# A change to a kernel

A Trainium2 kernel in Tile. Each change is traced through the code before it is run; then its result is given, and at the end why.

## The inputs

From the reference program:

~~~python
D_MODEL = 2048
BATCH = 1
SEQ = 512
DEPTH = 1
DEC_BATCH = 8
DEC_SEQ = 8
PAST_LEN = 4096
PAGE_SIZE = 128
N_META = 16
D_A = 1536
LRU_BLOCK = 128
N_LRU_BLOCKS = D_A // LRU_BLOCK
CONV_A = 4
LRU_C = 8.0
D_B = 1024
N_SC_GROUPS = 8
CONV_B = 3
D_MIX = D_A + D_B
D_IN = 2 * D_A + 3 * D_B
D_FF = 3 * D_MODEL
CONV_F = 3
EPS = 1e-6
kernel_name = "hymba_rglru_shortconv_convffn_step"
_first_inputs = setup_inputs
_narrow_inputs = setup_inputs
~~~

The reference program's inputs, by name, type and shape:

~~~text
x_prompt: float32 [1, 512, 2048]
x_sample: float32 [8, 8, 2048]
state_lru_h: float32 [1, 8, 1536]
state_lru_conv: float32 [1, 8, 3, 1536]
state_sconv: float32 [1, 8, 2, 1024]
state_ffn_conv: float32 [1, 8, 2, 6144]
meta_tokens: float32 [16, 2048]
g_mix: float32 [1, 2048]
w_in: float32 [1, 2048, 6144]
conv_a_w: float32 [1, 4, 1536]
conv_a_b: float32 [1, 1536]
w_gate_a: float32 [1, 12, 128, 128]
b_gate_a: float32 [1, 1536]
w_gate_x: float32 [1, 12, 128, 128]
b_gate_x: float32 [1, 1536]
lru_lambda: float32 [1, 1536]
conv_b_w: float32 [1, 3, 1024]
g_out_a: float32 [1, 1536]
g_out_b: float32 [1, 1024]
w_o: float32 [1, 2560, 2048]
g_ffn: float32 [1, 2048]
w_up: float32 [1, 2048, 12288]
conv_f_w: float32 [1, 3, 6144]
conv_f_b: float32 [1, 6144]
w_down: float32 [1, 6144, 2048]
g_final: float32 [2048]
~~~

## The kernel

This version passes the check below.

~~~python
from contextlib import ExitStack
import concourse.bass as bass
import concourse.tile as tile
from concourse import mybir
from concourse._compat import with_exitstack
F32 = mybir.dt.float32
F32R = mybir.dt.float32r
AF = mybir.ActivationFunctionType
ALU = mybir.AluOpType
P = 128
EPS = 1e-6
NM, NP, DB, DS = 16, 512, 8, 8
T = NM + NP + DB * DS
TP = NM + NP
KD = 16
NA, NB, NF = 12, 8, 48
NFA = 32
T0 = 12
URGENT = 0
AHEAD = 5
T1 = 16
NTM = T - T0
NTF = T - T1
_CSTS = [("g_mix", KD), ("caw", NA * 4), ("cab", NA), ("bga", NA), ("bgx", NA), ("lam", NA),
         ("cbw", NB * 3), ("go", NA + NB), ("gf", KD), ("cfw", NF * 3), ("cfb", NF),
         ("gz", KD), ("sh", NA * 8), ("src", NA * 24), ("ssc", NB * 16)]
CO = {}
_o = 0
for _n, _w in _CSTS:
    CO[_n] = (_o, _w)
    _o += _w
NCST = _o
SO = {}
_o = 0
for _n, _w in [("h", NA * 9), ("rc", NA * 27), ("sc", NB * 18)]:
    SO[_n] = (_o, _w)
    _o += _w
NST = _o
WAIT_A, WAIT_B = 28, 15
SEQ = ["A", "B", "A", "A", "B"] * 4
OCH = [4, 3, 4, 4, 2, 3]
DCH = [4] * 10 + [3, 2, 3]
FIRST = 3
GATE_AT = (4, 6)
PARTS = [(0, 320), (320, 576)]
def program():
    prog = []
    blocks = []
    na = nb = 0
    for s in SEQ:
        if s == "A":
            blocks.append(("A", na))
            na += 1
        else:
            blocks.append(("B", nb))
            nb += 1
    def ft_steps(job, col, src):
        return [((src, k, col), job, k, k == KD - 1) for k in range(KD)]
    def mixer_jobs(b):
        kind, n = b
        if kind == "A":
            return [ft_steps(("xa", n), n, "w_in"), ft_steps(("ga", n), NA + n, "w_in")]
        return [ft_steps((nm, n), 2 * NA + o + n, "w_in")
                for nm, o in (("gc", NB), ("vb", 2 * NB), ("gb", 0))]
    def gate_steps(n):
        return [(("w_gate_a", n, 0), ("gr", n), 0, True), (("w_gate_x", n, 0), ("gi", n), 0, True)]
    def interleave(jobs):
        out = []
        for k in range(KD):
            for j in jobs:
                out.append(j[k])
        return out
    bounds = []
    e = 0
    for c in OCH:
        bounds.append((e, e + c))
        e += c
    nxt = 0
    def ochunk(c):
        a, z = bounds[c]
        out = []
        for f in range(KD):
            for j in range(a, z):
                kind, n = blocks[j]
                row = n if kind == "A" else NA + n
                out.append((("w_o", row, f), ("o", c, f), j, j == z - 1, j == a))
        return out
    todo = []
    for b in blocks:
        js = mixer_jobs(b)
        for j in js:
            todo.append(("ft", j))
        if b[0] == "A":
            todo.append(("g", gate_steps(b[1])))
        todo.append(("end", None))
    head = [t for t in todo if t[0] == "ft"][:FIRST]
    prog += interleave([t[1] for t in head])
    owed = []
    def put(steps):
        for n, t in enumerate(steps):
            prog.append(t)
            if owed and n in GATE_AT:
                prog.append(owed.pop(0))
    i = 0
    for kind, t in todo:
        if kind == "ft":
            if not any(t is h[1] for h in head):
                put(t)
        elif kind == "g":
            owed += t
        else:
            while nxt < len(OCH) - 2 and bounds[nxt][1] <= i:
                put(ochunk(nxt))
                nxt += 1
            i += 1
    while nxt < len(OCH):
        put(ochunk(nxt))
        nxt += 1
    bounds_f = []
    e = 0
    for c in DCH:
        bounds_f.append((e, e + c))
        e += c
    def dchunk(c, half=None):
        a, z = bounds_f[c]
        out = []
        for f in range(KD):
            for j in range(a, z):
                out.append((("w_down", j, f), ("d", c, f, half), j, j == z - 1, j == a))
        return out
    nxt = 0
    fj = []
    for n in range(NF):
        fj.append(ft_steps(("fg", n), n, "w_up"))
        fj.append(ft_steps(("fv", n), NF + n, "w_up"))
    prog += interleave(fj[:FIRST])
    fj[FIRST - 1] = None
    for i in range(FIRST, 2 * NF):
        prog += fj[i]
        if i % 2:
            while nxt < len(DCH) - 2 and bounds_f[nxt][1] <= i // 2:
                prog += dchunk(nxt)
                nxt += 1
    while nxt < len(DCH) - 1:
        prog += dchunk(nxt)
        nxt += 1
    for h in range(len(PARTS)):
        prog += dchunk(nxt, h)
    return prog
PROG = program()
SPL = 4
RAW = 2 * SPL
NLAST = KD * DCH[-1]
NBODY = len(PROG) - NLAST * len(PARTS)
def groups():
    g = [list(range(i, min(i + SPL, NBODY))) for i in range(0, NBODY, SPL)]
    e = NBODY + NLAST
    return g + [list(range(i, min(i + SPL, e))) for i in range(NBODY, e, SPL)]
GROUPS = groups()
NGB = -(-NBODY // SPL)
NU = -(-len(GROUPS) // 2)
@with_exitstack
def step_kernel(ctx: ExitStack, tc: tile.TileContext, w: bass.AP, x: bass.AP, cst: bass.AP,
                sfc: bass.AP,
                out: bass.AP, st: bass.AP, fst: bass.AP):
    nc = tc.nc
    pool = lambda n, b, **k: ctx.enter_context(tc.tile_pool(name=n, bufs=b, **k))
    one = pool("one", 1)
    raw_p = pool("raw", 2)
    spl_p = pool("spl", 6)
    ks_p = pool("ks", 5)
    wk = pool("wk", 1)
    ps_p = pool("ps", 3, space=bass.MemoryType.PSUM)
    aux_p = pool("aux", 1, space=bass.MemoryType.PSUM)
    C = one.tile([P, NCST], F32, name="C")
    S = one.tile([P, NST], F32, name="S")
    def cs(n):
        o, wd = CO[n]
        return C[:, o:o + wd]
    def cv(n, i, per=1):
        o, _ = CO[n]
        return C[:, o + i * per:o + (i + 1) * per]
    def ss(n, i, per):
        o, _ = SO[n]
        return S[:, o + i * per:o + (i + 1) * per]
    x1 = [one.tile([P, T], F32, name=f"x1_{k}") for k in range(KD)]
    ones = one.tile([P, P], F32, name="ones")
    ones_r = one.tile([P, P], F32R, name="ones_r")
    epst = one.tile([P, 1], F32, name="epst")
    rstd = one.tile([P, T], F32, name="rstd")
    sp4 = one.tile([P, NA], F32, name="sp4")
    xh, xl = [None] * KD, [None] * KD
    V, A, G = nc.vector, nc.scalar, nc.gpsimd
    def tt(o, a, b, op, e=None):
        (e or V).tensor_tensor(out=o, in0=a, in1=b, op=op)
    def stt(o, a, s, b, op0, op1):
        V.scalar_tensor_tensor(out=o, in0=a, scalar=s, in1=b, op0=op0, op1=op1)
    def ts(o, a, s1, s2, op0, op1=None):
        if op1 is None:
            V.tensor_scalar(out=o, in0=a, scalar1=s1, scalar2=None, op0=op0)
        else:
            V.tensor_scalar(out=o, in0=a, scalar1=s1, scalar2=s2, op0=op0, op1=op1)
    def act(o, a, f, **k):
        A.activation(out=o, in_=a, func=f, **k)
    M, AD, SU = ALU.mult, ALU.add, ALU.subtract
    def smp(t, o, per):
        return t[:, o:o + DB * per].rearrange("p (b s) -> p b s", b=DB)
    def sooner():
        return tc.high_priority(offset=URGENT)
    def evac(o, a, b, op):
        with sooner():
            tt(o, a, b, op)
    raws, spls = {}, {}
    state = {"raw": 0, "spl": 0}
    def load_raw():
        u = state["raw"]
        t = raw_p.tile([P, RAW, P], F32, tag="raw", name="raw")
        if u < 4:
            for h in range(2):
                nc.sync.dma_start(out=t[:, SPL * h:SPL * h + SPL], in_=w[u, :, SPL * h:SPL * h + SPL])
        else:
            nc.sync.dma_start(out=t, in_=w[u])
        raws[u] = t
        state["raw"] += 1
    def split_next():
        q = state["spl"]
        u, h = divmod(q, 2)
        while state["raw"] <= u:
            load_raw()
        n = len(GROUPS[q])
        src = raws[u][:, SPL * h:SPL * h + n]
        if h or q == len(GROUPS) - 1:
            del raws[u]
        if q < NGB:
            hi = spl_p.tile([P, SPL, P], F32R, tag="wh", name="wh")
            lo = spl_p.tile([P, SPL, P], F32R, tag="wl", name="wl")
        else:
            hi = one.tile([P, SPL, P], F32R, tag=f"xh{q - NGB}", name="lh")
            lo = one.tile([P, SPL, P], F32R, tag=f"xl{q - NGB}", name="ll")
        with sooner():
            if q == 0:
                V.tensor_copy(out=hi[:, 0:n], in_=src)
            else:
                act(hi[:, 0:n], src, AF.Copy)
            tt(lo[:, 0:n], src, hi[:, 0:n].bitcast(F32), SU)
        spls[q] = (hi, lo)
        state["spl"] += 1
    def weight(i, ahead):
        if i >= NBODY:
            q, o = divmod((i - NBODY) % NLAST, SPL)
            q += NGB
        else:
            q, o = divmod(i, SPL)
        while state["spl"] <= min(q + ahead, len(GROUPS) - 1):
            split_next()
        for p in [p for p in spls if p < min(q, NGB)]:
            del spls[p]
        hi, lo = spls[q]
        return hi[:, o, :], lo[:, o, :]
    def load_x(k):
        nc.scalar.dma_start(out=x1[k], in_=x[:, k, :])
    def split_x(k, c0, g):
        n = T - c0
        xh[k] = one.tile([P, T], F32R, tag=f"xh{k}", name=f"xh{k}")
        xl[k] = one.tile([P, T], F32R, tag=f"xl{k}", name=f"xl{k}")
        s = cv(g, k)
        act(xh[k][:, 0:n], x1[k][:, c0:T], AF.Copy, scale=s)
        stt(xl[k][:, 0:n], x1[k][:, c0:T], s, xh[k][:, 0:n].bitcast(F32), M, SU)
    ssq = {}
    def square_x(k, c0):
        n = T - c0
        e = k % 2
        if k < 2:
            ssq[e] = wk.tile([P, 620], F32, tag=("w9", "w6")[e], name="ssq", bufs=1)
            act(ssq[e][:, 0:n], x1[k][:, c0:T], AF.Square)
        else:
            sq = wk.tile([P, T], F32, tag="sq", name="sq", bufs=2)
            act(sq[:, 0:n], x1[k][:, c0:T], AF.Square)
            tt(ssq[e][:, 0:n], ssq[e][:, 0:n], sq[:, 0:n], AD, V if e else G)
        if k == KD - 1:
            tt(ssq[0][:, 0:n], ssq[0][:, 0:n], ssq[1][:, 0:n], AD)
    def col_sums(src, n):
        a = aux_p.tile([P, 2, 512], F32, tag="aux", name="aux")
        m = n // 2
        for h in range(2):
            nc.tensor.matmul(a[:, h, 0:m], ones, src[:, h * m:(h + 1) * m], start=True, stop=True)
        return a[:, :, 0:m]
    def row_norm(n):
        a = col_sums(ssq[0][:, 0:n], n)
        m = n // 2
        d = rstd[:, 0:n]
        v = wk.tile([P, T], F32, tag="sq", name="v", bufs=2)[:, 0:n]
        e = wk.tile([P, T], F32, tag="sq", name="e", bufs=2)[:, 0:n]
        ts(v.rearrange("p (h m) -> p h m", h=2), a, 1.0 / (KD * P), EPS, M, AD)
        V.reciprocal(out=d, in_=v)
        act(d, d, AF.Sqrt)
        tt(e, d, d, M)
        tt(e, e, v, M)
        ts(e, e, -0.5, 1.5, M, AD)
        tt(d, d, e, M)
    def decay():
        sm = lambda n: one.tile([P, NA], F32, tag=n, name=n)
        y, e, s, s2, p = sm("dy"), sm("de"), sm("dsx"), sm("ds2"), sm("dp")
        lam = cs("lam")
        ts(y, lam, -1.0, None, M)
        tt(y, lam, y, ALU.max)
        act(e, y, AF.Tanh, scale=1.0 / 32)
        ts(s, e, 1.0, None, AD)
        V.reciprocal(out=s, in_=s)
        ts(e, e, -1.0, 1.0, M, AD)
        tt(e, e, s, M)
        for _ in range(4):
            tt(e, e, e, M)
        ts(s, e, 2.0, None, AD)
        V.reciprocal(out=s, in_=s)
        tt(s, s, e, M)
        tt(s2, s, s, M)
        ts(p, s2, 1.0 / 15, 1.0 / 13, M, AD)
        for j in (11, 9, 7, 5, 3, 1):
            tt(p, p, s2, M)
            ts(p, p, 1.0 / j, None, AD)
        tt(p, p, s, M)
        ts(y, lam, -1.0, 0.0, M, ALU.max)
        ts(y, y, 4.0, None, M)
        stt(sp4, p, 8.0, y, M, AD)
    live = {}
    ks = {}
    def prompt_even(ps, n):
        return ps[:, :, 0:n // 2]
    later = []
    def defer(n, fn):
        later.append([n, fn])
    def group_norm(y, j, g, wait):
        y = y[:, 0:NTM]
        m = NTM // 2
        sq = wk.tile([P, T], F32, tag="sq", name="sq", bufs=2)[:, 0:NTM]
        sh = wk.tile([P, 620], F32R, tag="w4", name="sh", bufs=1)[:, 0:NTM]
        sl = wk.tile([P, 620], F32R, tag="w5", name="sl", bufs=1)[:, 0:NTM]
        act(sq, y, AF.Square)
        act(sh, sq, AF.Copy)
        tt(sl, sq, sh.bitcast(F32), SU, G)
        def rest():
            a = aux_p.tile([P, 2, 512], F32, tag="aux", name="aux")
            for r in (sh, sl):
                for h in range(2):
                    nc.tensor.matmul(a[:, h, 0:m], ones_r, r[:, h * m:(h + 1) * m],
                                     start=r is sh, stop=r is sl)
            act(sq.rearrange("p (h m) -> p h m", h=2), a[:, :, 0:m], AF.Sqrt, scale=1.0 / P,
                bias=epst)
            V.reciprocal(out=sq, in_=sq)
            stt(y, y, cv("go", g), sq, M, M)
            hi = ks_p.tile([P, NTM], F32R, tag="kh", name="kh")
            lo = ks_p.tile([P, NTM], F32R, tag="kl", name="kl")
            act(hi, y, AF.Copy)
            tt(lo, y, hi.bitcast(F32), SU, G)
            ks[j] = (hi, lo)
        defer(wait, rest)
    XW = 3 + TP + DB * 11
    CW = TP + DB * 11
    fa = ia = fb = ib = None
    def done_xa(n, ps):
        xg = wk.tile([P, 620], F32, tag="w0", name="xg", bufs=1)
        G.memset(xg[:, 0:3], 0.0)
        G.tensor_copy(out=smp(xg, 531, 11)[:, :, 0:3],
                      in_=cv("src", n, 24).rearrange("p (b s) -> p b s", b=DB))
        evac(xg[:, 3:531].rearrange("p (h m) -> p h m", h=2), ps[:, :, 0:264],
           rstd[:, 0:TP].rearrange("p (h m) -> p h m", h=2), M)
        evac(smp(xg, 531, 11)[:, :, 3:11], ps[:, 1, 264:328].rearrange("p (b s) -> p b s", b=DB),
           smp(rstd, TP, 8), M)
        xc = wk.tile([P, 620], F32, tag="w1", name="xc", bufs=1)
        o = xc[:, 0:CW]
        ts(o, xg[:, 0:CW], cv("caw", 4 * n), cv("cab", n), M, AD)
        for k in range(1, 4):
            stt(o, xg[:, k:k + CW], cv("caw", 4 * n + k), o, M, AD)
        s = ss("rc", n, 27)
        G.tensor_copy(out=s[:, 0:3], in_=xg[:, 528:531])
        G.tensor_copy(out=s[:, 3:27].rearrange("p (b s) -> p b s", b=DB),
                      in_=smp(xg, 531, 11)[:, :, 8:11])
        ch = wk.tile([P, 620], F32R, tag="w2", name="ch", bufs=1)
        cl = wk.tile([P, 620], F32R, tag="w3", name="cl", bufs=1)
        act(ch[:, 0:CW], o, AF.Copy)
        tt(cl[:, 0:CW], o, ch[:, 0:CW].bitcast(F32), SU)
        live["xc", n] = (xc, ch, cl)
    def done_gr(n, ps):
        r = wk.tile([P, 620], F32, tag="w4", name="r", bufs=1)
        act(r[:, 0:CW].rearrange("p (h m) -> p h m", h=2), ps[:, :, 0:CW // 2], AF.Sigmoid,
            bias=cv("bga", n))
        act(r[:, 0:CW], r[:, 0:CW], AF.Tanh, scale=sp4[:, n:n + 1])
        live["t", n] = r
    def done_gi(n, ps):
        xc, _, _ = live.pop(("xc", n))
        t = live.pop(("t", n))[:, 0:CW]
        i = wk.tile([P, 620], F32, tag="w5", name="i", bufs=1)[:, 0:CW]
        act(i.rearrange("p (h m) -> p h m", h=2), ps[:, :, 0:CW // 2], AF.Sigmoid,
            bias=cv("bgx", n))
        q = wk.tile([P, 620], F32, tag="w6", name="q", bufs=1)[:, 0:CW]
        act(q, t, AF.Sqrt, scale=4.0)
        tt(i, i, xc[:, 0:CW], M, G)
        ts(t, t, 1.0, None, AD)
        V.reciprocal(out=t, in_=t)
        tt(q, q, t, M)
        tt(i, i, q, M)
        ts(t, t, 2.0, -1.0, M, AD)
        G.memset(smp(t, TP, 11)[:, :, 0:3], 0.0)
        G.memset(smp(i, TP, 11)[:, :, 0:2], 0.0)
        G.tensor_copy(out=smp(i, TP, 11)[:, :, 2:3],
                      in_=cv("sh", n, 8).rearrange("p (b s) -> p b s", b=DB))
        h = q
        V.tensor_tensor_scan(out=h, data0=t, data1=i, initial=0.0, op0=M, op1=AD)
        s = ss("h", n, 9)
        G.tensor_copy(out=s[:, 0:1], in_=h[:, TP - 1:TP])
        G.tensor_copy(out=s[:, 1:9].rearrange("p (b s) -> p b s", b=DB),
                      in_=smp(h, TP, 11)[:, :, 10:11])
        live["h", n] = h
        finish_a(n)
    def done_ga(n, ps):
        g = wk.tile([P, 620], F32, tag="w7", name="g", bufs=2)
        evac(g[:, 0:NTM].rearrange("p (h m) -> p h m", h=2), ps[:, :, 0:NTM // 2],
           rstd[:, T0:T].rearrange("p (h m) -> p h m", h=2), M)
        act(g[:, 0:NTM], g[:, 0:NTM], AF.Gelu_apprx_tanh)
        live["g", n] = g
        finish_a(n)
    def finish_a(n):
        if ("h", n) not in live or ("g", n) not in live:
            return
        h, g = live.pop(("h", n)), live.pop(("g", n))
        m = TP - T0
        tt(g[:, 0:m], g[:, 0:m], h[:, T0:TP], M, G)
        tt(smp(g, m, 8), smp(g, m, 8), smp(h, TP, 11)[:, :, 3:11], M, G)
        group_norm(g, SEQI["A", n], n, WAIT_A)
    MP = TP - T0
    def done_gc(n, ps):
        c = wk.tile([P, 620], F32, tag="w8", name="c", bufs=1)
        evac(c[:, 0:MP].rearrange("p (h m) -> p h m", h=2), ps[:, :, 0:MP // 2],
           rstd[:, T0:TP].rearrange("p (h m) -> p h m", h=2), M)
        evac(c[:, MP:NTM], ps[:, 1, MP // 2:MP // 2 + 64], rstd[:, TP:T], M)
        tt(c[:, 0:NTM], c[:, 0:NTM], rstd[:, T0:T], M, G)
        live["c", n] = c
    def done_vb(n, ps):
        c = live.pop(("c", n))
        u = wk.tile([P, 620], F32, tag="w9", name="u", bufs=1)
        G.memset(u[:, 0:2], 0.0)
        G.tensor_copy(out=smp(u, 2 + MP, 10)[:, :, 0:2],
                      in_=cv("ssc", n, 16).rearrange("p (b s) -> p b s", b=DB))
        evac(u[:, 2:2 + MP].rearrange("p (h m) -> p h m", h=2), ps[:, :, 0:MP // 2],
           c[:, 0:MP].rearrange("p (h m) -> p h m", h=2), M)
        evac(smp(u, 2 + MP, 10)[:, :, 2:10],
           ps[:, 1, MP // 2:MP // 2 + 64].rearrange("p (b s) -> p b s", b=DB), smp(c, MP, 8), M)
        o = c[:, 0:MP + 80]
        ts(o, u[:, 0:MP + 80], cv("cbw", 3 * n), None, M)
        for k in (1, 2):
            stt(o, u[:, k:k + MP + 80], cv("cbw", 3 * n + k), o, M, AD)
        s = ss("sc", n, 18)
        G.tensor_copy(out=s[:, 0:2], in_=u[:, MP:MP + 2])
        G.tensor_copy(out=s[:, 2:18].rearrange("p (b s) -> p b s", b=DB),
                      in_=smp(u, 2 + MP, 10)[:, :, 8:10])
        live["uc", n] = c
    def done_gb(n, ps):
        c = live.pop(("uc", n))
        y = wk.tile([P, 620], F32, tag="w7", name="y", bufs=2)
        evac(y[:, 0:NTM].rearrange("p (h m) -> p h m", h=2), ps[:, :, 0:NTM // 2],
           rstd[:, T0:T].rearrange("p (h m) -> p h m", h=2), M)
        tt(y[:, 0:MP], y[:, 0:MP], c[:, 0:MP], M)
        tt(smp(y, MP, 8), smp(y, MP, 8), smp(c, MP, 10)[:, :, 2:10], M)
        group_norm(y, SEQI["B", n], NA + n, WAIT_B)
    def done_o(c, f, ps):
        v = x1[f][:, T0:T].rearrange("p (h m) -> p h m", h=2)
        evac(v, ps[:, :, 0:NTM // 2], v, AD)
        if c == len(OCH) - 1:
            for k in ([f - 1] if f else []) + ([f] if f == KD - 1 else []):
                split_x(k, T0, "gf")
                square_x(k, T0)
            if f == KD - 1:
                defer(9, lambda: row_norm(NTM))
    def part(a, b, n, per):
        a, n = (a, n) if n < NFA else (b, n - NFA)
        return a[:, per * n:per * n + per]
    def done_fg(n, ps):
        b = wk.tile([P, 620], F32, tag="w0" if n % 2 else "w1", name="fb", bufs=1)
        G.tensor_copy(out=smp(b, MP, 10)[:, :, 0:2],
                      in_=part(ia, ib, n, 16).rearrange("p (b s) -> p b s", b=DB))
        evac(b[:, 0:MP].rearrange("p (h m) -> p h m", h=2), ps[:, :, 0:MP // 2],
           rstd[:, 0:MP].rearrange("p (h m) -> p h m", h=2), M)
        evac(smp(b, MP, 10)[:, :, 2:10],
           ps[:, 1, MP // 2:MP // 2 + 64].rearrange("p (b s) -> p b s", b=DB), smp(rstd, MP, 8), M)
        o = wk.tile([P, 620], F32, tag="w4" if n % 2 else "w5", name="fo", bufs=1)[:, 0:592]
        ts(o, b[:, 2:594], cv("cfw", 3 * n), None, M)
        for k in (1, 2):
            stt(o, b[:, 2 + k:594 + k], cv("cfw", 3 * n + k), o, M, AD)
        s = part(fa, fb, n, 18)
        G.tensor_copy(out=s[:, 0:2], in_=b[:, MP - 2:MP])
        G.tensor_copy(out=s[:, 2:18].rearrange("p (b s) -> p b s", b=DB),
                      in_=smp(b, MP, 10)[:, :, 8:10])
        act(o, o, AF.Gelu_apprx_tanh, bias=cv("cfb", n))
        live["fo", n] = o
    def done_fv(n, ps):
        o = live.pop(("fo", n))
        v = wk.tile([P, 620], F32, tag="w6" if n % 2 else "w8", name="fv", bufs=1)
        evac(v[:, 0:NTF].rearrange("p (h m) -> p h m", h=2), ps[:, :, 0:NTF // 2],
           rstd[:, 4:4 + NTF].rearrange("p (h m) -> p h m", h=2), M)
        tt(v[:, 0:NP], v[:, 0:NP], o[:, 0:NP], M)
        tt(smp(v, NP, 8), smp(v, NP, 8), smp(o, NP, 10)[:, :, 2:10], M)
        hi = ks_p.tile([P, NTM], F32R, tag="kh", name="kh")
        lo = ks_p.tile([P, NTM], F32R, tag="kl", name="kl")
        act(hi[:, 0:NTF], v[:, 0:NTF], AF.Copy)
        tt(lo[:, 0:NTF], v[:, 0:NTF], hi[:, 0:NTF].bitcast(F32), SU)
        ks[100 + n] = (hi, lo)
    def done_d(c, f, half, ps):
        if half is None:
            v = x1[f][:, T1:T].rearrange("p (h m) -> p h m", h=2)
            evac(v, ps[:, :, 0:NTF // 2], v, AD)
            return
        a, z = PARTS[half]
        n = z - a
        v = x1[f][:, T1 + a:T1 + z]
        evac(v, ps[:, 0, 0:n], v, AD)
        end = half == len(PARTS) - 1
        if f == 0:
            live["sz"] = wk.tile([P, 620], F32, tag="w0", name="sz", bufs=1)
            act(live["sz"][:, 0:n], v, AF.Square)
        else:
            sq = wk.tile([P, T], F32, tag="sq", name="sq", bufs=2)
            act(sq[:, 0:n], v, AF.Square)
            tt(live["sz"][:, 0:n], live["sz"][:, 0:n], sq[:, 0:n], AD)
        if f in ONPOOL:
            act(v, v, AF.Copy, scale=cv("gz", f))
        if f == KD - 1:
            sz = live["sz"]
            if end:
                final_norm(sz, a, n, end)
            else:
                defer(4, lambda: final_norm(sz, a, n, end))
    ONPOOL = (2, 5, 8, 11, 14)
    def final_norm(sz, a, n, end):
        au = aux_p.tile([P, 2, 512], F32, tag="aux", name="aux")
        nc.tensor.matmul(au[:, 0, 0:n], ones, sz[:, 0:n], start=True, stop=True)
        rz = wk.tile([P, 620], F32, tag="w7", name="rz", bufs=2)[:, 0:n]
        act(rz, au[:, 0, 0:n], AF.Sqrt, scale=1.0 / (KD * P), bias=epst)
        V.reciprocal(out=rz, in_=rz)
        for g in range(KD // 2):
            def two(g=g):
                if end:
                    t = one.tile([P, 2, T // 2], F32, tag=("xh%d" if g % 2 else "xl%d") % (12 + g // 2),
                                 name="yo")
                for k in (2 * g, 2 * g + 1):
                    vk = x1[k][:, T1 + a:T1 + a + n]
                    o = t[:, k % 2, 0:n] if end else vk
                    if k in ONPOOL:
                        tt(o, vk, rz, M, G)
                    else:
                        stt(o, vk, cv("gz", k), rz, M, M)
                    if not end:
                        nc.sync.dma_start(out=out[:, k, a:a + n], in_=vk)
                if end:
                    nc.sync.dma_start(out=out[:, 2 * g:2 * g + 2, a:a + n], in_=t[:, :, 0:n])
            if end:
                two()
            else:
                defer(2 + 3 * g, two)
    SEQI = {}
    cnt = {"A": 0, "B": 0}
    for j, s_ in enumerate(SEQ):
        SEQI[s_, cnt[s_]] = j
        cnt[s_] += 1
    def spans(job):
        nm = job[0]
        if nm == "xa":
            return [(0, 264), (264, 328)]
        if nm in ("ga", "gb"):
            return [(T0, 290), (T0 + 290, 290)]
        if nm in ("gc", "vb"):
            return [(T0, 258), (T0 + 258, 322)]
        if nm in ("gr", "gi"):
            return [(0, 308), (308, 308)]
        if nm == "o":
            return [(0, 290), (290, 290)]
        if nm == "fg":
            return [(0, 258), (258, 322)]
        if nm == "fv":
            return [(4, 288), (292, 288)]
        if job[3] is None:
            return [(0, 288), (288, 288)]
        a, z = PARTS[job[3]]
        return [(a, z - a)]
    done = {"xa": done_xa, "ga": done_ga, "gc": done_gc, "vb": done_vb, "gb": done_gb,
            "gr": done_gr, "gi": done_gi, "o": done_o, "fg": done_fg, "fv": done_fv, "d": done_d}
    V.memset(epst, EPS)
    act(epst, epst, AF.Copy)
    o_, w_ = CO["g_mix"]
    nc.scalar.dma_start(out=C[:, o_:o_ + w_], in_=cst[:, o_:o_ + w_])
    load_x(0)
    load_raw()
    for k in range(1, 6):
        load_x(k)
    V.memset(ones, 1.0)
    act(ones_r, ones, AF.Copy)
    psum = {}
    nload, nsplit = 6, 0
    mm = None
    for i, step in enumerate(PROG):
        wt, job, k, last = step[:4]
        first = step[4] if len(step) > 4 else (k == 0 or job[0] in ("gr", "gi"))
        if i < FIRST * KD and i % FIRST == 0:
            while nload < min(2 * k + 6, KD):
                load_x(nload)
                nload += 1
                if nload == KD:
                    nc.scalar.dma_start(out=C[:, o_ + w_:], in_=cst[:, o_ + w_:])
            while nsplit < min(k + 5 + k // 2, KD):
                split_x(nsplit, 0, "g_mix")
                square_x(nsplit, 0)
                nsplit += 1
            if k == 11:
                with tc.issue_after(mm.ins):
                    row_norm(T)
                decay()
        wh, wl = weight(i, min(AHEAD, i // 4) if i < NBODY - 32 else AHEAD + (i - NBODY + 32) // 4)
        nm = job[0]
        if nm in ("gr", "gi"):
            _, rh, rl = live["xc", job[1]]
        elif nm == "o":
            rh, rl = ks[k]
        elif nm == "d":
            rh, rl = ks[100 + k]
        else:
            rh, rl = xh[k], xl[k]
        if job not in psum:
            if nm in ("gr", "gi"):
                psum[job] = aux_p.tile([P, 2, 512], F32, tag="aux", name="aux")
            else:
                psum[job] = ps_p.tile([P, 2, 512], F32, tag="ps", name="ps")
        ps = psum[job]
        sp = spans(job)
        for m, (l, r) in enumerate(((wh, rh), (wh, rl), (wl, rh))):
            for b, (c0, n) in enumerate(sp):
                mm = nc.tensor.matmul(ps[:, b, 0:n], l, r[:, c0:c0 + n],
                                      start=(first and m == 0), stop=(last and m == 2))
        if last:
            del psum[job]
            done[nm](*job[1:], ps)
        due = [e for e in later if e[0] <= 0]
        later[:] = [e for e in later if e[0] > 0]
        for e in later:
            e[0] -= 1
        if due:
            with tc.issue_after(mm.ins):
                for e in due:
                    e[1]()
        if i + 1 < len(PROG) and nm == "o" and PROG[i + 1][1][0] == "fg":
            nc.gpsimd.dma_start(out=st, in_=S)
            fa = wk.tile([P, NFA * 18], F32, tag="w2", name="fa", bufs=1)
            ia = wk.tile([P, NFA * 16], F32, tag="w3", name="ia", bufs=1)
            fi = wk.tile([P, (NF - NFA) * 34], F32, tag="w9", name="fi", bufs=1)
            fb, ib = fi[:, 0:(NF - NFA) * 18], fi[:, (NF - NFA) * 18:]
            nc.gpsimd.dma_start(out=ia, in_=sfc[:, 0:NFA * 16])
            nc.gpsimd.dma_start(out=ib, in_=sfc[:, NFA * 16:])
        if job == ("fv", NF - 1) and last:
            nc.gpsimd.dma_start(out=fst[:, 0:NFA * 18], in_=fa)
            nc.gpsimd.dma_start(out=fst[:, NFA * 18:], in_=fb)
def _tiles(a):
    r, c = a.shape
    return a.reshape(r // P, P, c // P, P)
def _fm(a, per):
    import numpy as np
    a = np.asarray(a).reshape(per, -1, P)
    return a.transpose(2, 1, 0).reshape(P, -1)
def kernel(**inputs):
    import numpy as np
    import concourse.bacc as _bacc
    from concourse.bass_utils import run_bass_kernel_spmd as _run
    I = {k: np.asarray(v) for k, v in inputs.items()}
    src = {n: _tiles(I[n][0]) for n in ("w_in", "w_o", "w_up", "w_down")}
    gates = {n: I[n][0] for n in ("w_gate_a", "w_gate_x")}
    W = np.zeros((NU, P, RAW, P), np.float32)
    for q, i, o in [(q, i, j) for q, g in enumerate(GROUPS) for j, i in enumerate(g)]:
        u, o = q // 2, q % 2 * SPL + o
        n, a, b = PROG[i][0]
        W[u, :, o, :] = gates[n][a] if n in gates else src[n][a, :, b, :]
    tok = np.concatenate([I["meta_tokens"], I["x_prompt"][0],
                          I["x_sample"].reshape(DB * DS, -1)], axis=0)
    X = np.ascontiguousarray(tok.reshape(T, KD, P).transpose(2, 1, 0))
    parts = {
        "g_mix": _fm(I["g_mix"][0], 1), "caw": _fm(I["conv_a_w"][0], 4),
        "cab": _fm(I["conv_a_b"][0], 1), "bga": _fm(I["b_gate_a"][0], 1),
        "bgx": _fm(I["b_gate_x"][0], 1), "lam": _fm(I["lru_lambda"][0], 1),
        "cbw": _fm(I["conv_b_w"][0], 3),
        "go": np.concatenate([_fm(I["g_out_a"][0], 1), _fm(I["g_out_b"][0], 1)], axis=1),
        "gf": _fm(I["g_ffn"][0], 1), "cfw": _fm(I["conv_f_w"][0], 3),
        "cfb": _fm(I["conv_f_b"][0], 1), "gz": _fm(I["g_final"], 1),
        "sh": _fm(I["state_lru_h"][0], 8), "src": _fm(I["state_lru_conv"][0], 24),
        "ssc": _fm(I["state_sconv"][0], 16),
    }
    cst = np.ascontiguousarray(np.concatenate([parts[n] for n, _ in _CSTS], axis=1))
    arrays = {"w": W, "x": X, "cst": cst,
              "sfc": np.ascontiguousarray(_fm(I["state_ffn_conv"][0], 16))}
    nc = _bacc.Bacc("TRN2", target_bir_lowering=False, num_devices=1)
    args = [nc.dram_tensor(n, a.shape, mybir.dt.from_np(a.dtype), kind="ExternalInput").ap()
            for n, a in arrays.items()]
    args.append(nc.dram_tensor("y", (P, KD, NTF), F32, kind="ExternalOutput").ap())
    args.append(nc.dram_tensor("st", (P, NST), F32, kind="ExternalOutput").ap())
    args.append(nc.dram_tensor("fst", (P, NF * 18), F32, kind="ExternalOutput").ap())
    with tile.TileContext(nc) as tc:
        step_kernel(tc, *args)
    r = _run(nc, [arrays], core_ids=[0])
    y = np.asarray(r.results[0]["y"]).transpose(2, 1, 0).reshape(NTF, KD * P)
    s = np.asarray(r.results[0]["st"])
    def state(a, tiles, per):
        a = a.reshape(P, tiles, 9, per).transpose(2, 3, 1, 0).reshape(9, per, tiles * P)
        return a[None, 0:1], a[None, 1:9]
    so = {n: s[:, o:o + wd] for n, (o, wd) in SO.items()}
    ph, sh = state(so["h"], NA, 1)
    prc, src_ = state(so["rc"], NA, 3)
    psc, ssc = state(so["sc"], NB, 2)
    pfc, sfc = state(np.asarray(r.results[0]["fst"]), NF, 2)
    c = np.ascontiguousarray
    return (c(y[None, 0:NP]), c(y[NP:].reshape(DB, DS, -1)), c(ph[:, :, 0]), c(prc), c(psc), c(pfc),
            c(sh[:, :, 0]), c(src_), c(ssc), c(sfc))
~~~

## The check

Each version is built for the chip and then run in the instruction-level simulator with its race detector on. The run must end, and the outputs must be finite and agree with the reference within bounds. A version can fail by a data race, a semaphore race, a deadlock, NaN or inf, wrong values, a read of memory that it has not written, or a refusal by the build. The simulator fills memory that was never written with NaN and refuses most reads of bytes that still belong to an earlier tile. Tile gives a tile its slot at its first write; tiles of one tag take their slots in the order in which the code first writes them, while other ready work may be reordered; a deadlock over slots is found when the kernel is built. The race detector takes semaphore waits and drains, with what follows from them, as order. Queue order serves between TensorE's matmuls and transposes, except in the row-tile case below; on another engine it does not order a compute instruction's write after an earlier compute instruction's read, whatever the distance. It also counts as data races, when nothing orders them, two engines on one PSUM bank and 32-partition quadrant, reads included; two matmuls from different row tiles of one tiling mode into one bank and quadrant; and two Pool instructions in which different Q7 cores both read or both write the same 16 partitions, the cores being counted from each operand's start partition. A wait on an engine's compute instruction covers its earlier compute instructions. Most reads of SBUF or PSUM bytes last written under another tensor's name are refused, padding included.

## Change 1, to the kernel above

~~~diff
--- before.py
+++ after.py
@@ -16,12 +16,13 @@
 NA, NB, NF = 12, 8, 48
 NFA = 32
 T0 = 12
-URGENT = 0
+URGENT = 60
+NWARM = 8
 AHEAD = 5
 T1 = 16
 NTM = T - T0
 NTF = T - T1
-_CSTS = [("g_mix", KD), ("caw", NA * 4), ("cab", NA), ("bga", NA), ("bgx", NA), ("lam", NA),
+_CSTS = [("g_mix", KD), ("lam", NA), ("caw", NA * 4), ("cab", NA), ("bga", NA), ("bgx", NA),
          ("cbw", NB * 3), ("go", NA + NB), ("gf", KD), ("cfw", NF * 3), ("cfb", NF),
          ("gz", KD), ("sh", NA * 8), ("src", NA * 24), ("ssc", NB * 16)]
 CO = {}
@@ -36,12 +37,12 @@
     SO[_n] = (_o, _w)
     _o += _w
 NST = _o
-WAIT_A, WAIT_B = 28, 15
+WAIT_A, WAIT_B = 26, 15
 SEQ = ["A", "B", "A", "A", "B"] * 4
 OCH = [4, 3, 4, 4, 2, 3]
 DCH = [4] * 10 + [3, 2, 3]
 FIRST = 3
-GATE_AT = (4, 6)
+GATE_AT = (7, 9)
 PARTS = [(0, 320), (320, 576)]
 def program():
     prog = []
@@ -205,11 +206,13 @@
     M, AD, SU = ALU.mult, ALU.add, ALU.subtract
     def smp(t, o, per):
         return t[:, o:o + DB * per].rearrange("p (b s) -> p b s", b=DB)
-    def sooner():
-        return tc.high_priority(offset=URGENT)
-    def evac(o, a, b, op):
-        with sooner():
-            tt(o, a, b, op)
+    def evac(o, a, b, op, early=False):
+        if early:
+            act(o, a, AF.Copy)
+            tt(o, o, b, op)
+        else:
+            with tc.high_priority(offset=URGENT):
+                tt(o, a, b, op)
     raws, spls = {}, {}
     state = {"raw": 0, "spl": 0}
     def load_raw():
@@ -237,12 +240,11 @@
         else:
             hi = one.tile([P, SPL, P], F32R, tag=f"xh{q - NGB}", name="lh")
             lo = one.tile([P, SPL, P], F32R, tag=f"xl{q - NGB}", name="ll")
-        with sooner():
-            if q == 0:
-                V.tensor_copy(out=hi[:, 0:n], in_=src)
-            else:
-                act(hi[:, 0:n], src, AF.Copy)
-            tt(lo[:, 0:n], src, hi[:, 0:n].bitcast(F32), SU)
+        if q == 0:
+            V.tensor_copy(out=hi[:, 0:n], in_=src)
+        else:
+            act(hi[:, 0:n], src, AF.Copy)
+        tt(lo[:, 0:n], src, hi[:, 0:n].bitcast(F32), SU)
         spls[q] = (hi, lo)
         state["spl"] += 1
     def weight(i, ahead):
@@ -258,7 +260,7 @@
         hi, lo = spls[q]
         return hi[:, o, :], lo[:, o, :]
     def load_x(k):
-        nc.scalar.dma_start(out=x1[k], in_=x[:, k, :])
+        nc.sync.dma_start(out=x1[k], in_=x[:, k, :])
     def split_x(k, c0, g):
         n = T - c0
         xh[k] = one.tile([P, T], F32R, tag=f"xh{k}", name=f"xh{k}")
@@ -269,8 +271,8 @@
     ssq = {}
     def square_x(k, c0):
         n = T - c0
-        e = k % 2
-        if k < 2:
+        e = int(k % 4 == 3)
+        if k in (0, 3):
             ssq[e] = wk.tile([P, 620], F32, tag=("w9", "w6")[e], name="ssq", bufs=1)
             act(ssq[e][:, 0:n], x1[k][:, c0:T], AF.Square)
         else:
@@ -295,9 +297,8 @@
         V.reciprocal(out=d, in_=v)
         act(d, d, AF.Sqrt)
         tt(e, d, d, M)
-        tt(e, e, v, M)
-        ts(e, e, -0.5, 1.5, M, AD)
-        tt(d, d, e, M)
+        stt(e, e, -0.5, v, M, M)
+        stt(d, e, 1.5, d, AD, M)
     def decay():
         sm = lambda n: one.tile([P, NA], F32, tag=n, name=n)
         y, e, s, s2, p = sm("dy"), sm("de"), sm("dsx"), sm("ds2"), sm("dp")
@@ -364,9 +365,9 @@
         G.tensor_copy(out=smp(xg, 531, 11)[:, :, 0:3],
                       in_=cv("src", n, 24).rearrange("p (b s) -> p b s", b=DB))
         evac(xg[:, 3:531].rearrange("p (h m) -> p h m", h=2), ps[:, :, 0:264],
-           rstd[:, 0:TP].rearrange("p (h m) -> p h m", h=2), M)
+           rstd[:, 0:TP].rearrange("p (h m) -> p h m", h=2), M, n == 0)
         evac(smp(xg, 531, 11)[:, :, 3:11], ps[:, 1, 264:328].rearrange("p (b s) -> p b s", b=DB),
-           smp(rstd, TP, 8), M)
+           smp(rstd, TP, 8), M, n == 0)
         xc = wk.tile([P, 620], F32, tag="w1", name="xc", bufs=1)
         o = xc[:, 0:CW]
         ts(o, xg[:, 0:CW], cv("caw", 4 * n), cv("cab", n), M, AD)
@@ -416,7 +417,7 @@
     def done_ga(n, ps):
         g = wk.tile([P, 620], F32, tag="w7", name="g", bufs=2)
         evac(g[:, 0:NTM].rearrange("p (h m) -> p h m", h=2), ps[:, :, 0:NTM // 2],
-           rstd[:, T0:T].rearrange("p (h m) -> p h m", h=2), M)
+           rstd[:, T0:T].rearrange("p (h m) -> p h m", h=2), M, n == 0)
         act(g[:, 0:NTM], g[:, 0:NTM], AF.Gelu_apprx_tanh)
         live["g", n] = g
         finish_a(n)
@@ -427,13 +428,13 @@
         m = TP - T0
         tt(g[:, 0:m], g[:, 0:m], h[:, T0:TP], M, G)
         tt(smp(g, m, 8), smp(g, m, 8), smp(h, TP, 11)[:, :, 3:11], M, G)
-        group_norm(g, SEQI["A", n], n, WAIT_A)
+        group_norm(g, SEQI["A", n], n, WAIT_A if n else 2 * WAIT_A)
     MP = TP - T0
     def done_gc(n, ps):
         c = wk.tile([P, 620], F32, tag="w8", name="c", bufs=1)
         evac(c[:, 0:MP].rearrange("p (h m) -> p h m", h=2), ps[:, :, 0:MP // 2],
-           rstd[:, T0:TP].rearrange("p (h m) -> p h m", h=2), M)
-        evac(c[:, MP:NTM], ps[:, 1, MP // 2:MP // 2 + 64], rstd[:, TP:T], M)
+           rstd[:, T0:TP].rearrange("p (h m) -> p h m", h=2), M, n == 0)
+        evac(c[:, MP:NTM], ps[:, 1, MP // 2:MP // 2 + 64], rstd[:, TP:T], M, n == 0)
         tt(c[:, 0:NTM], c[:, 0:NTM], rstd[:, T0:T], M, G)
         live["c", n] = c
     def done_vb(n, ps):
@@ -480,9 +481,9 @@
         G.tensor_copy(out=smp(b, MP, 10)[:, :, 0:2],
                       in_=part(ia, ib, n, 16).rearrange("p (b s) -> p b s", b=DB))
         evac(b[:, 0:MP].rearrange("p (h m) -> p h m", h=2), ps[:, :, 0:MP // 2],
-           rstd[:, 0:MP].rearrange("p (h m) -> p h m", h=2), M)
+           rstd[:, 0:MP].rearrange("p (h m) -> p h m", h=2), M, n < 2)
         evac(smp(b, MP, 10)[:, :, 2:10],
-           ps[:, 1, MP // 2:MP // 2 + 64].rearrange("p (b s) -> p b s", b=DB), smp(rstd, MP, 8), M)
+           ps[:, 1, MP // 2:MP // 2 + 64].rearrange("p (b s) -> p b s", b=DB), smp(rstd, MP, 8), M, n < 2)
         o = wk.tile([P, 620], F32, tag="w4" if n % 2 else "w5", name="fo", bufs=1)[:, 0:592]
         ts(o, b[:, 2:594], cv("cfw", 3 * n), None, M)
         for k in (1, 2):
@@ -497,7 +498,7 @@
         o = live.pop(("fo", n))
         v = wk.tile([P, 620], F32, tag="w6" if n % 2 else "w8", name="fv", bufs=1)
         evac(v[:, 0:NTF].rearrange("p (h m) -> p h m", h=2), ps[:, :, 0:NTF // 2],
-           rstd[:, 4:4 + NTF].rearrange("p (h m) -> p h m", h=2), M)
+           rstd[:, 4:4 + NTF].rearrange("p (h m) -> p h m", h=2), M, n < 1)
         tt(v[:, 0:NP], v[:, 0:NP], o[:, 0:NP], M)
         tt(smp(v, NP, 8), smp(v, NP, 8), smp(o, NP, 10)[:, :, 2:10], M)
         hi = ks_p.tile([P, NTM], F32R, tag="kh", name="kh")
@@ -585,23 +586,31 @@
     done = {"xa": done_xa, "ga": done_ga, "gc": done_gc, "vb": done_vb, "gb": done_gb,
             "gr": done_gr, "gi": done_gi, "o": done_o, "fg": done_fg, "fv": done_fv, "d": done_d}
     V.memset(epst, EPS)
-    act(epst, epst, AF.Copy)
-    o_, w_ = CO["g_mix"]
+    warm = one.tile([P, 1], F32, name="warm")
+    act(warm, epst, AF.Sigmoid)
+    o_, w_ = 0, KD + NA
     nc.scalar.dma_start(out=C[:, o_:o_ + w_], in_=cst[:, o_:o_ + w_])
     load_x(0)
     load_raw()
-    for k in range(1, 6):
+    for k in range(1, 8):
         load_x(k)
     V.memset(ones, 1.0)
     act(ones_r, ones, AF.Copy)
+    wz = wk.tile([P, 512], F32R, tag="w1", name="wz", bufs=1)
+    zz = wk.tile([P, 512], F32, tag="w0", name="zz", bufs=1)
+    G.memset(zz, 0.0)
+    V.tensor_copy(out=wz, in_=zz)
+    wa = aux_p.tile([P, 2, 512], F32, tag="aux", name="aux")
+    for _ in range(NWARM):
+        nc.tensor.matmul(wa[:, 0, :], wz[:, 0:P], wz, start=True, stop=True)
     psum = {}
-    nload, nsplit = 6, 0
+    nload, nsplit = 8, 0
     mm = None
     for i, step in enumerate(PROG):
         wt, job, k, last = step[:4]
         first = step[4] if len(step) > 4 else (k == 0 or job[0] in ("gr", "gi"))
         if i < FIRST * KD and i % FIRST == 0:
-            while nload < min(2 * k + 6, KD):
+            while nload < min(2 * k + 8, KD):
                 load_x(nload)
                 nload += 1
                 if nload == KD:
@@ -610,10 +619,11 @@
                 split_x(nsplit, 0, "g_mix")
                 square_x(nsplit, 0)
                 nsplit += 1
-            if k == 11:
+            if k == 8:
+                decay()
+            if k == 14:
                 with tc.issue_after(mm.ins):
                     row_norm(T)
-                decay()
         wh, wl = weight(i, min(AHEAD, i // 4) if i < NBODY - 32 else AHEAD + (i - NBODY + 32) // 4)
         nm = job[0]
         if nm in ("gr", "gi"):
~~~

### Trace

1. The hunks in order.
 - Constants: `URGENT` 60, `NWARM` 8; `lam` moves to second in `_CSTS`; `WAIT_A` 28→26; `GATE_AT` (4, 6)→(7, 9).
 - `evac` gains `early`: an ACT copy out of PSUM, then an in-place VectorE multiply. Otherwise it runs at raised priority.
 - `split_next` loses its priority block.
 - `load_x` moves to the sync queue.
 - `square_x`: other partial sums, on tags w9 and w6.
 - `row_norm`: two fused ops replace three.
 - Early flags on `xa`, `ga`, `gc`, `fg`, `fv`.
 - `finish_a`: wait `2 * WAIT_A` for n = 0. This concerns tags w4, w5, sq, w7 and aux.
 - Prologue: `warm`, a first C load of 28 columns, 8 x loads, `wz` (w1), `zz` (w0), `wa` (aux), 8 matmuls.
 - Main loop: loads start at 8; `decay` at k = 8, `row_norm` at k = 14.

2. Constants. `CO` and the host's `cst` are both built from `_CSTS`, so the new order agrees. `o_, w_ = 0, KD + NA` is 28 columns, exactly `g_mix` (0 to 16) and `lam` (16 to 28). The rest is loaded when `nload == KD`. With `min(2 * k + 8, KD)` that is 8, 10, 12, 14, 16, so at k = 4. `decay` at k = 8 reads `lam` only, from the first load. Closed.

3. Splits and squares. The bound `k + 5 + k // 2` gives 5, 6, 8, 9, 11, 12, 14, 15, 16 for k = 0 to 8, never above the loads, and always above k. In `square_x`, k = 0 makes `ssq[0]`; k = 1 and 2 have e = 0 and add on Pool; k = 3 makes `ssq[1]`; k = 7, 11, 15 add on VectorE. At 15 the two sums are joined. On the second use in `done_o`, k = 0 and k = 3 make new tiles before any add to them. All 16 squares enter once, and the sum is written by k = 8, before `row_norm` at k = 14, whose `rstd` is first wanted at i = 45.

4. `row_norm` arithmetic. `stt(e, e, -0.5, v, M, M)` gives −0.5·d²·v, and `stt(d, e, 1.5, d, AD, M)` gives (1.5 − 0.5·d²·v)·d. This equals the old three lines.

5. Early `evac`. ACT reads PSUM and writes SBUF in fp32, which is legal; `tt(o, o, b, op)` then has both inputs in SBUF from partition 0. Each PSUM tile has its own banks, and Tile orders the ACT read after the matmuls. In `fg` and `xg` the same columns are written as before.

6. Warm matmuls. `zz` is all written by Pool, then copied to `wz` as F32R; the matmul is [128,128] by [128,512] into 512 fp32, one bank. Each starts and stops its own group. `wa` has no reader, so it frees aux after its matmuls. `warm` is written by its activation from `epst`, which the memset fills. No unwritten read.

7. Sync queue. Can an x load sit behind a raw load that waits for matmuls needing that x? Raw u is requested by split 2u, when all readers of raw u−2 are already issued in the code; the split slots likewise need only steps already emitted, whose x tiles were loaded earlier in the code. No such circle.

8. The deferred norm. Steps 0 to 47 interleave `FIRST` = 3 jobs: xa0, ga0, gc0, finishing at i = 45, 46, 47. The gates of A0 are owed and go into vb0: n = 0 to 7 are i = 48 to 55, gr0 is 56, n = 8 and 9 are 57 and 58, gi0 is 59, n = 10 to 15 are 60 to 65. `done_gi(0)` at 59 calls `finish_a(0)`, and g is live since 46, so `group_norm` runs for A0 at i = 59 with wait 52. An entry with wait n appended at step i drops to n − 1 at the end of that step, so it is due at i + n: A0's `rest` comes at i = 111.

9. gb0 is i = 66 to 81, so `done_gb(0)` calls `group_norm` for B0 at i = 81 with wait 15, and its `rest` comes at i = 96. Thus the norms begin in the order A0, B0 but end in the order B0, A0. Before the change gi0 was at 56 with wait 28, so A0's `rest` came at 84, ahead of B0's 96.

10. Slots under that reversal. `sh = wk.tile([P, 620], F32R, tag="w4", name="sh", bufs=1)` is written at once by `act(sh, sq, AF.Copy)`, at 59 for A0 and 81 for B0. A0's `sh` is read by the matmuls in its `rest`, so w4 stays A0's until those have run. B0's `sh` needs that one slot. `sl` on w5 is the same.

11. Could A0's `rest` run early enough to free w4? Reordering of ready work alone might permit it, since the mixer matmuls at 97 to 111 are xa1 (82 to 97) and ga1 (98 to 113) and do not read B0's norm. But both `rest` calls take `aux_p.tile(..., tag="aux")` from a pool with one buffer, and first writes of one tag keep code order: B0's aux (96) before A0's aux (111). No other aux tile falls between 59 and 111; gr1 comes later, in xa2 at 122.

12. The circle: B0's aux is first written by a matmul reading B0's `sh`; B0's `sh` waits for the w4 slot held by A0's `sh`; that is freed by A0's `rest` matmuls; these write A0's aux, which must follow B0's aux. No raised priority breaks it.

13. Remaining places. Tag sq has two buffers, so A0 and B0 both fit and give no second cause. Tag w7 also has two, and g of A1 comes at 113, after 111. Later A blocks use wait 26, which does not undo the circle at B0. The new `one` tile is 4 bytes per partition; space hardly grows.

14. Weighing: arithmetic, layout, loads and new operands all hold. The doubled wait for n = 0 puts A0's `rest` after B0's while w4 and aux each have one slot. The circle holds on every schedule, and it should be found while the kernel is built, before any value exists. The forecast is a deadlock.

Verdict before the run: it deadlocks (chance of passing: 4 in 100).

### Result

The version deadlocked.

~~~text
DeadlockException: Deadlock detected!
Tile sh_997 (needed by I-1000, InstActivation from kernel.py::205) is waiting for a slot of tag 'w4' of pool 'wk' (bufs=1); all of that tag's slots are held by sh_814.
Tile xg_2644 (needed by I-2645, InstMemset from kernel.py::364) is waiting for a slot of tag 'w0' of pool 'wk' (bufs=1); all of that tag's slots are held by xg_1437.
Tile g_1276 (needed by I-1277, InstTensorTensor from kernel.py::196) is waiting for a slot of tag 'w7' of pool 'wk' (bufs=2); all of that tag's slots are held by g_687, y_992.
Tile xc_1442 (needed by I-1443, InstTensorScalarPtr from kernel.py::203) is waiting for a slot of tag 'w1' of pool 'wk' (bufs=1); all of that tag's slots are held by xc_1136.
Tile u_4442 (needed by I-4443, InstMemset from kernel.py::443) is waiting for a slot of tag 'w9' of pool 'wk' (bufs=1); all of that tag's slots are held by u_3059.
Tile wh_1935 (needed by I-1937, InstActivation from kernel.py::205) is waiting for a slot of tag 'wh' (without tag= or offset=, a tile's tag is its name) of pool 'spl' (bufs=6); all of that tag's slots are held by wh_1162, wh_1190, wh_1484, wh_1824, wh_1854, wh_1893.
Tile raw_2062 (needed by I-2063, InstDMACopy from kernel.py::225) is waiting for a slot of tag 'raw' (without tag= or offset=, a tile's tag is its name) of pool 'raw' (bufs=2); all of that tag's slots are held by raw_1933, raw_1991.
If the tiles on a line above must be live at the same time, raise bufs= for their tag or give some of them another tag.
  line 712, in kernel: with tile.TileContext(nc) as tc:
~~~

## Trying a fix

Step 12 found this circle. The message's sh_997 is B0's, waiting for w4 under sh_814, A0's; g_687 and y_992, holding w7, are those blocks' tiles. A0's `rest` must come by i = 96, so its wait may be at most 37; 30 keeps it longer than `WAIT_A`.

~~~diff
--- before.py
+++ after.py
@@ -429,5 +429,5 @@
         tt(g[:, 0:m], g[:, 0:m], h[:, T0:TP], M, G)
         tt(smp(g, m, 8), smp(g, m, 8), smp(h, TP, 11)[:, :, 3:11], M, G)
-        group_norm(g, SEQI["A", n], n, WAIT_A if n else 2 * WAIT_A)
+        group_norm(g, SEQI["A", n], n, WAIT_A if n else WAIT_A + 4)
     MP = TP - T0
     def done_gc(n, ps):
~~~

A0's `rest` moves from 111 to 89, before B0's at 96, so aux and w4 follow one order. A1's norm starts at 125 and ends at 151, before gr2 at 156 takes w4 and aux; A2's ends at 185, before B1 starts at 197. No tile is added. What remains is a fault hidden by the deadlock, in the early evacuations, warm matmuls or x loads; none was found there, so a pass is likely. Chance of passing: 90 in 100.

The patched version passed the check.

The patched version passed: with A0's `rest` at 89 the build completes, and no race, bad value or unwritten read shows in the remaining hunks. It was not run on a chip. The patch cures the fault and adds no ordering of its own. It gives up 22 of the 52 steps of deferral, while A0's wait stays 4 above `WAIT_A`. The limit of 37 was counted, not run, and no other line needs mending.

## Why change 1 failed

Tiles of one tag are first written in code order, so a tile that still holds a single-buffer slot must not need, for its release, a first write that comes, on its own tag, after one that depends on a write waiting for that same slot. The rule joins w4 and aux here through the 52 steps of `2 * WAIT_A`. Before the change gi0 at step 56 and wait 28 protected the lines: A0's `rest` came at 84, ahead of B0's at 96.

On a chip. The build stops while the instructions are being ordered, so no program exists and nothing reaches a chip.

The trace in hindsight. Step 12 decided it, resting on the counts of steps 8 to 11; recounted, these hold, as does xa2's gr1 at 122. The result settles that w4 is a held slot and that the build finds the cycle; the later waits in the message (xg, g, xc, u, wh, raw) fit as its consequences. The printed message does not list aux. That half of the circle follows from the ordering rule and the counts, and the patch, which alters only A0's wait, bears it out. Step 7 is too broad about the split slots: at i = 3340 the look-ahead is 6, so split 841 is requested while group 835, which holds one of the six slots, still has its four steps to come. All x loads come far earlier in the code, so the conclusion of step 7 about them stands. The patched version keeps the rest of the change, so the doubts that steps 2 to 7 closed produced no failure in that run.

To carry over. When a change moves or lengthens a deferred job, count its due step against that of the next job sharing its tags. If the earlier job holds the last free slot of one tag, the later job needs that slot before its first write on another tag, and the earlier job's finish is queued behind that write, the build deadlocks.
